# Two-layer transformer trunk with convolution, memory and differential attention, and MLPs

A Trainium2 kernel in Tile, and a series of changes to it. Each change is traced through the code, then its result is given.

The kernel keeps activations transposed, with features on the 128 partitions and 512 tokens along the free dimension, and runs a convolution layer and a differential-attention layer, each with memory attention and an MLP. Weights stream by DMA from `wall` into three `raw` slots, ScalarE and VectorE or GpSimd split each piece into a high and a low F32R part, and every `product` adds three TensorE matmuls in PSUM. PSUM is shared out as three `g` banks for the large products, one bank for head-norm sums and four `misc` banks for scores, transposes and small results. Head norms and attention are Python generators on a heap with a clock, which `drive` interleaves with the weight products, so the order of the code is fixed when the kernel is traced. Semaphores between engines and waits for free slots are generated from the recorded reads and writes of the tiles.

## The inputs

The reference program's inputs, by name, type and shape:

~~~text
x: float32 [1, 512, 1024]
mem: float32 [1, 256, 1024]
norm_mix: float32 [2, 1024]
norm_mlp: float32 [2, 1024]
a_w_in: float32 [1, 1024, 2560]
a_conv: float32 [1, 3, 768]
b_w_q: float32 [1, 1024, 1024]
b_q_norm: float32 [1, 64]
b_lam: float32 [1, 4, 64]
b_subln: float32 [1, 128]
kv_norm: float32 [1024]
w_kv: float32 [1024, 1536]
k_norm: float32 [64]
mem_norm: float32 [1024]
w_mem_kv: float32 [2, 1024, 512]
mem_q_norm: float32 [2, 64]
mem_k_norm: float32 [2, 64]
w_o: float32 [2, 1024, 1024]
w_up: float32 [2, 1024, 4096]
w_down: float32 [2, 4096, 1024]
~~~

## The kernel

This version passes the check below.

~~~python
import heapq
from contextlib import ExitStack
import numpy as np
import concourse.bass as bass
import concourse.tile as tile
from concourse import mybir
from concourse._compat import with_exitstack
F32 = mybir.dt.float32
F32R = mybir.dt.float32r
AF = mybir.ActivationFunctionType
ALU = mybir.AluOpType
AX = mybir.AxisListType
PSUM = bass.MemoryType.PSUM
P = 128
D = 1024
KT = D // P
S = 512
M = 256
NF = 4
CONV = 768
NH = 6
EPS = 1e-6
SUBLN_EPS = 1e-5
HSCALE = 0.125
LAM_INIT = 0.8 - 0.6 * float(np.exp(-0.3 * 1))
MASKED = -1.0e30
SHUF = [i + 8 if i < 8 else i - 8 if i < 16 else i for i in range(32)]
WO_A = (6, 7, 0, 1)
WO_B = (2, 3)
SEG = 4
AHEAD = 3
LO_ON_POOL = ("wo1",)
WARM = 9
SUMS, ROOTS, NEXT_ROOT, VT = 5, 8, 3, 2
MEM_LAG = 16
MEM_PACE = (10, 8, 5)
PACE = (4, 7, 4)
ROOT0 = 4
MEMA, MEMB = 2, 5
ROPE_INV = (1.0, 0.193922758102417, 0.03760603070259094, 0.00729266507551074, 0.001414213445968926,
            0.00027424818836152554, 5.3182957344688475e-05, 1.0313385246263351e-05)
LAYER_B = ([(0, t) for t in range(6)] + [(1, t) for t in range(5)] + [(2, t) for t in range(4)]
           + [(1, 5), (2, 4), (2, 5)])
WO1 = ([(d, k) for d in range(3) for k in WO_A] + [(d, k) for d in range(3) for k in WO_B]
       + [(d, k) for d in range(3, KT) for k in WO_A + WO_B])
WO2 = ([(d, 4) for d in range(6)] + [(d, 5) for d in range(6)]
       + [(d, 4) for d in range(6, KT)] + [(d, 5) for d in range(6, KT)])
def _unit_list():
    u = []
    u += [("qmA", t, KT) for t in range(2)]
    for m in range(NH):
        if m == MEMA:
            u += [("mkv", 0, t, KT) for t in range(4)]
        if m == MEMB:
            u += [("mkv", 1, t, KT) for t in range(4)]
        u += [("win", CONV + m * P, KT), ("win", 2 * CONV + m * P, KT), ("win", m * P, KT)]
    u += [("woA", d, KT) for d in range(KT)]
    def mlp(l):
        r = []
        for q in range(NF):
            r += [("up", l, q * KT + f, KT) for f in range(KT)]
            r += [("dn", l, q, d, KT) for d in range(KT)]
        return r
    u += mlp(0)
    u += [("qB", 768 + t * P, KT) for t in range(2)]
    for p, t in LAYER_B:
        if t < 4:
            u += [("qk" if t < 2 else "kk", p * P + (t % 2) * 64, KT)]
        else:
            u += [("kv", 768 + (2 * p + t - 4) * P, KT)]
    u += [("wo1", i, KT) for i in range(len(WO1) // KT)]
    u += [("wo2", i, KT) for i in range(len(WO2) // KT)]
    u += mlp(1)
    return u
UNITS = _unit_list()
OFFS = [0]
for _u in UNITS:
    OFFS.append(OFFS[-1] + P * P * _u[-1])
def _pack_weights(a_w_in, b_w_q, w_kv, w_mem_kv, w_o, w_up, w_down):
    wall = np.empty(OFFS[-1], np.float32)
    def cols(w, c0):
        return w[:, c0 : c0 + P].reshape(-1, P, P).transpose(1, 0, 2)
    for u, off in zip(UNITS, OFFS):
        kind = u[0]
        if kind == "qmA":
            b = cols(a_w_in[0], 3 * CONV + u[1] * P)
        elif kind == "win":
            b = cols(a_w_in[0], u[1])
        elif kind == "mkv":
            b = cols(w_mem_kv[u[1]], u[2] * P)
        elif kind == "woA":
            b = cols(w_o[0], u[1] * P)
        elif kind == "up":
            b = cols(w_up[u[1]], u[2] * P)
        elif kind == "dn":
            b = cols(w_down[u[1]][u[2] * D : (u[2] + 1) * D], u[3] * P)
        elif kind == "qB":
            b = cols(b_w_q[0], u[1])
        elif kind == "kv":
            b = cols(w_kv, u[1])
        elif kind in ("qk", "kk"):
            w = b_w_q[0] if kind == "qk" else w_kv
            c0 = u[1]
            b = cols(np.concatenate([w[:, c0 : c0 + 64], w[:, c0 + 384 : c0 + 448]], axis=1), 0)
        else:
            seq = (WO1 if kind == "wo1" else WO2)[u[1] * KT : (u[1] + 1) * KT]
            b = np.stack([w_o[1][k * P : (k + 1) * P, d * P : (d + 1) * P] for d, k in seq], axis=1)
        n = P * P * u[-1]
        wall[off : off + n] = np.ascontiguousarray(b).reshape(-1)
    return wall
C_MIX0, C_MIX1, C_MLP0, C_MLP1, C_KV, C_MEM = 0, 8, 16, 24, 32, 40
C_CONV = 48
C_QN, C_KN = 66, 68
C_MQ, C_MK = 70, 72
C_SUB = 74
C_LAM = 75
NCST = C_LAM + 256
def _pack_consts(norm_mix, norm_mlp, kv_norm, mem_norm, a_conv, b_q_norm, k_norm, mem_q_norm,
                 mem_k_norm, b_subln, b_lam):
    c = np.zeros((P, NCST), np.float32)
    for c0, g in ((C_MIX0, norm_mix[0]), (C_MIX1, norm_mix[1]), (C_MLP0, norm_mlp[0]),
                  (C_MLP1, norm_mlp[1]), (C_KV, kv_norm), (C_MEM, mem_norm)):
        c[:, c0 : c0 + 8] = g.reshape(8, P).T
    for j in range(3):
        c[:, C_CONV + j * 6 : C_CONV + j * 6 + 6] = a_conv[0][j].reshape(6, P).T
    partner = np.arange(64)
    partner[:8] += 8
    partner[8:16] -= 8
    for c0, g in ((C_QN, b_q_norm[0]), (C_KN, k_norm)):
        c[:, c0] = np.tile(g, 2)
        c[:, c0 + 1] = np.tile(g[partner], 2)
    for l in range(2):
        c[:, C_MQ + l] = np.tile(mem_q_norm[l], 2)
        c[:, C_MK + l] = np.tile(mem_k_norm[l], 2)
    c[:, C_SUB] = b_subln[0]
    c[:, C_LAM :] = b_lam[0].reshape(1, 256)
    return c
def _shape_consts():
    t = np.zeros((P, P + 512), np.float32)
    t[:, 0:128] = np.eye(P)
    for k in range(4):
        for r in (0, 32):
            t[r + 2 * k, 128 + k * P : 128 + k * P + 64] = 1.0
            t[r + 2 * k + 1, 128 + k * P + 64 : 128 + k * P + 128] = 1.0
    inv = np.array(ROPE_INV, np.float32)
    ang = (np.arange(S, dtype=np.float32)[None, :] * inv[:, None]).astype(np.float32)
    cos = np.cos(ang.astype(np.float64)).astype(np.float32)
    sin = np.sin(ang.astype(np.float64)).astype(np.float32)
    cs = np.zeros((P, 2, S), np.float32)
    cs[:, 0, :] = 1.0
    for b in (0, 64):
        cs[b : b + 8, 0] = cos
        cs[b + 8 : b + 16, 0] = cos
        cs[b : b + 8, 1] = -sin
        cs[b + 8 : b + 16, 1] = sin
    return t, cs
@with_exitstack
def trunk_kernel(ctx: ExitStack, tc: tile.TileContext, xT, memT, wall, cst, shp, csn, out):
    nc = tc.nc
    act, dve, pool, pe = nc.scalar, nc.vector, nc.gpsimd, nc.tensor
    nc.scalar.preload_act_table_set("natural_log_exp_and_others")
    def mk(name, bufs=1, space=None):
        kw = {"space": space} if space is not None else {}
        return ctx.enter_context(tc.tile_pool(name=name, bufs=bufs, **kw))
    cpool = mk("cpool")
    xpool = mk("xpool", 8)
    xspool = mk("xspool")
    hpool = mk("hpool", 8)
    qpool = mk("qpool", 16)
    ptpool = mk("ptpool")
    mpool = mk("mpool", 4)
    wpool = mk("wpool")
    tpool = mk("tpool")
    spool = mk("spool", 4)
    pg = mk("pg", 3, PSUM)
    pn = mk("pn", 1, PSUM)
    pm_ = mk("pm", 4, PSUM)
    ptr = po = psc = pm_
    halves = [(i, h) for i, u in enumerate(UNITS) for h in range((u[-1] + SEG - 1) // SEG)]
    side = next(i for i, u in enumerate(UNITS) if u[:2] == ("up", 1))
    j = halves.index((side, 0))
    halves[j : j + 4] = [(side, 0), (side + 1, 0), (side, 1), (side + 1, 1)]
    first = {h: n for n, h in enumerate(halves)}
    st = {"raw": {}, "w": {}, "dma": 0, "prep": 0}
    def dma_to(n, between=()):
        between = list(between)
        while st["dma"] <= min(n, len(UNITS) - 1):
            i = st["dma"]
            kind, nb = UNITS[i][0], UNITS[i][-1]
            r = wpool.tile([P, KT, P], F32, tag="raw", name="raw", bufs=3)
            src = wall[OFFS[i] : OFFS[i] + P * P * nb].rearrange("(p b n) -> p b n", p=P, n=P)
            step = SEG if i < 2 or kind in ("qB", "kv", "qk", "kk") else nb
            if step == nb:
                nc.sync.dma_start(out=r[:, :nb, :], in_=src)
            for b0 in range(0, nb, step):
                rs = r[:, b0 : min(nb, b0 + step), :]
                if step < nb:
                    nc.sync.dma_start(out=rs, in_=src[:, b0 : min(nb, b0 + step), :])
                    for f in between[:2]:
                        f()
                    between = between[2:]
                if kind in ("qB", "kv", "qk", "kk"):
                    g0 = C_MIX1 if kind in ("qB", "qk") else C_KV
                    pool.tensor_tensor(
                        out=rs, in0=rs,
                        in1=cs[:, g0 + b0 : g0 + b0 + step].unsqueeze(2).to_broadcast([P, step, P]),
                        op=ALU.mult)
            st["raw"][i] = r
            st["dma"] += 1
    def prep_to(n):
        while st["prep"] <= min(n, len(halves) - 1):
            i, h = halves[st["prep"]]
            dma_to(i + 1)
            r = st["raw"][i]
            b0, b1 = h * SEG, min(UNITS[i][-1], h * SEG + SEG)
            rs = r[:, b0:b1, :]
            wh = wpool.tile([P, SEG, P], F32R, tag="wh", name="wh", bufs=4)
            wl = wpool.tile([P, SEG, P], F32R, tag="wl", name="wl", bufs=4)
            n_ = b1 - b0
            act.activation(out=wh[:, :n_, :], in_=rs, func=AF.Copy)
            eng = pool if i == side or UNITS[i][0] in LO_ON_POOL else dve
            eng.tensor_tensor(out=wl[:, :n_, :], in0=rs, in1=wh[:, :n_, :].bitcast(F32), op=ALU.subtract)
            st["w"][(i, h)] = (wh, wl)
            st["prep"] += 1
    cur = {"u": 0}
    def weights(b):
        i, b = cur["u"] + b // KT, b % KT
        prep_to(first[(i, b // SEG)] + AHEAD)
        wh, wl = st["w"][(i, b // SEG)]
        return wh[:, b % SEG, :], wl[:, b % SEG, :]
    def product(ps, w, src, start=True, stop=True):
        (wh, wl), (xh, xl) = w, src
        pe.matmul(out=ps, lhsT=wh, rhs=xh, start=start, stop=False)
        pe.matmul(out=ps, lhsT=wh, rhs=xl, start=False, stop=False)
        pe.matmul(out=ps, lhsT=wl, rhs=xh, start=False, stop=stop)
    def gemm_pieces(ps, srcs, order=range(KT), step=1, cols=slice(None)):
        u = cur["u"]
        cur["u"] += cols.stop in (None, S)
        for j, b in enumerate(order):
            prep_to(first[(u, b // SEG)] + AHEAD)
            wh, wl = (w_[:, b % SEG, :] for w_ in st["w"][(u, b // SEG)])
            product(ps, (wh, wl), [x_[:, cols] for x_ in srcs[b]], j == 0, j == len(order) - 1)
            if j % step == step - 1:
                yield
    def gemm(*a, **k):
        for _ in gemm_pieces(*a, **k):
            pass
    clock = {"now": 0.0, "n": 0}
    tasks = []
    def later(delay, task):
        heapq.heappush(tasks, (clock["now"] + delay, clock["n"], task))
        clock["n"] += 1
    def next_task():
        due, _, task = heapq.heappop(tasks)
        clock["now"] = max(clock["now"], due)
        d = next(task, None)
        if d is not None:
            later(d, task)
    def drive(*units):
        for u in units:
            for _ in u:
                clock["now"] += 1
                while tasks and tasks[0][0] <= clock["now"]:
                    next_task()
    def finish_tasks(done=lambda: False):
        while tasks and not done():
            next_task()
    jobs = []
    def submit(squares, sums, lag=SUMS):
        jobs.append((squares, sums, lag))
        if len(jobs) == 1:
            later(0, serve())
    def serve():
        while jobs:
            squares, sums, lag = jobs[0]
            parts = squares()
            yield lag
            sums(parts)
            jobs.pop(0)
    def gbank():
        return pg.tile([P, S], F32, tag="g", name="g")
    def split(hi, lo, src):
        act.activation(out=hi, in_=src, func=AF.Copy)
        dve.tensor_tensor(out=lo, in0=src, in1=hi.bitcast(F32), op=ALU.subtract)
    cs = cpool.tile([P, C_LAM], F32, name="cs")
    sh = cpool.tile([P, 128], F32, name="sh")
    onesr = cpool.tile([P, 128], F32R, name="onesr")
    indr = cpool.tile([P, 134], F32R, name="indr")
    er = cpool.tile([64, 512], F32R, name="er")
    y2 = cpool.tile([64, S], F32R, name="y2")
    rope = cpool.tile([P, 2, 2, S], F32, name="rope")
    eps_c = cpool.tile([P, 2], F32, name="eps_c")
    lam_t = cpool.tile([P, 4], F32, name="lam_t")
    sub_g = cpool.tile([P, 1], F32, name="sub_g")
    def load_consts():
        pool.memset(eps_c[:, 0:1], EPS)
        pool.memset(eps_c[:, 1:2], SUBLN_EPS * P / D)
        pool.memset(indr.bitcast(F32), 0.0)
        pool.memset(indr[0:64, 6:7].bitcast(F32), 1.0 / 64)
        pool.memset(indr[64:128, 7:8].bitcast(F32), 1.0 / 64)
        nc.sync.dma_start(out=cs, in_=cst[:, 0:C_LAM])
    def load_shape_consts():
        ind = tpool.tile([64, 512], F32, tag="att", name="ind", bufs=2)
        pool.memset(y2.bitcast(F32), 0.0)
        nc.sync.dma_start(out=sh, in_=shp[:, 0:128])
        nc.sync.dma_start(out=ind, in_=shp[0:64, 128:640])
        act.activation(out=er, in_=ind, func=AF.Copy)
    def head_gains():
        for c0, f in ((C_QN, HSCALE), (C_KN, 1.0), (C_MQ, HSCALE), (C_MK, 1.0)):
            g = cs[:, c0 : c0 + 2]
            act.activation(out=g, in_=g, func=AF.Copy, scale=-0.5 * f)
    def lam_consts():
        lt = tpool.tile([P, S], F32, tag="ob", name="lt")
        nc.sync.dma_start(out=lt[:, 0:256], in_=cst[:, C_LAM:])
        for m, c0 in ((0, C_QN), (1, C_KN)):
            nc.sync.dma_start(out=rope[:, m], in_=csn)
            for j in range(2):
                act.activation(out=rope[:, m, j, :], in_=rope[:, m, j, :], func=AF.Copy, scale=cs[:, c0 + j : c0 + j + 1])
        lv = lt[:, 0:256].rearrange("p (a b d) -> p a b d", a=2, b=2)
        lp = lt[:, 256:384].rearrange("p (a d) -> p a d", a=2)
        dve.tensor_tensor(out=lp, in0=lv[:, :, 0, :], in1=lv[:, :, 1, :], op=ALU.mult)
        dve.tensor_reduce(out=lam_t[:, 0:2], in_=lp, axis=AX.X, op=ALU.add)
        act.activation(out=lam_t[:, 0:2], in_=lam_t[:, 0:2], func=AF.Exp)
        dve.tensor_tensor(out=lam_t[:, 2:3], in0=lam_t[:, 1:2], in1=lam_t[:, 0:1], op=ALU.subtract)
        dve.tensor_scalar(out=lam_t[:, 2:3], in0=lam_t[:, 2:3], scalar1=-LAM_INIT, scalar2=None, op0=ALU.add)
        dve.tensor_scalar(out=sub_g, in0=cs[:, C_SUB : C_SUB + 1], scalar1=(1.0 - LAM_INIT) * (P / D) ** 0.5, scalar2=-0.5, op0=ALU.mult, op1=ALU.mult)
    def rsqrt(ms, rows, w, eps, y, tag="r"):
        a = tpool.tile([P, S], F32, tag=tag + "a", name="ra")[:rows, :w]
        y0 = tpool.tile([P, S], F32, tag=tag + "y", name="ry")[:rows, :w]
        act.activation(out=y0, in_=ms, func=AF.Ln, bias=eps_c[:rows, eps : eps + 1])
        act.activation(out=y0, in_=y0, func=AF.Exp, scale=-0.5)
        dve.scalar_tensor_tensor(out=a, in0=ms, scalar=eps_c[:rows, eps : eps + 1], in1=y0, op0=ALU.add, op1=ALU.mult)
        dve.scalar_tensor_tensor(out=a, in0=a, scalar=-0.5, in1=y0, op0=ALU.mult, op1=ALU.mult)
        dve.scalar_tensor_tensor(out=y, in0=a, scalar=1.5, in1=y0, op0=ALU.add, op1=ALU.mult)
    def rsqrt_m2(ms, rows, w, eps, tag="r"):
        a = tpool.tile([P, S], F32, tag=tag + "a", name="ra")[:rows, :w]
        y0 = tpool.tile([P, S], F32, tag=tag + "y", name="ry")[:rows, :w]
        act.activation(out=y0, in_=ms, func=AF.Ln, bias=eps_c[:rows, eps : eps + 1])
        act.activation(out=y0, in_=y0, func=AF.Exp, scale=-0.5)
        act.activation(out=a, in_=y0, func=AF.Square)
        dve.scalar_tensor_tensor(out=a, in0=ms, scalar=eps_c[:rows, eps : eps + 1], in1=a, op0=ALU.add, op1=ALU.mult)
        dve.scalar_tensor_tensor(out=a, in0=a, scalar=-3.0, in1=y0, op0=ALU.add, op1=ALU.mult)
        return a
    def x_tile():
        return xpool.tile([P, S], F32, tag="x", name="x")
    x = [x_tile() for _ in range(KT)]
    nrm = {}
    def norm_tile(k, src, g0, w, hi, lo, squares=True):
        if g0 is None:
            split(hi, lo, src)
        else:
            g = cs[:, g0 + k : g0 + k + 1]
            act.activation(out=hi, in_=src, func=AF.Identity, scale=g)
            dve.scalar_tensor_tensor(out=lo, in0=src, scalar=g, in1=hi.bitcast(F32), op0=ALU.mult, op1=ALU.subtract)
        if squares:
            norm_square(k, src, w)
    def norm_square(k, src, w, eng=None, by=None, tags=("sqf",)):
        def square(out):
            if by is None:
                act.activation(out=out, in_=src, func=AF.Square)
            else:
                by.tensor_tensor(out=out, in0=src, in1=src, op=ALU.mult)
        if k == 0:
            nrm["acc"] = tpool.tile([P, S], F32, tag="vt", name="acc")
            square(nrm["acc"][:, :w])
        else:
            acc = nrm["acc"][:, :w]
            sq = tpool.tile([P, S], F32, tag=tags[k % len(tags)], name="sqf")[:, :w]
            square(sq)
            eng = eng or (dve if k == KT - 1 else pool)
            eng.tensor_tensor(out=acc, in0=acc, in1=sq, op=ALU.add)
    def norm_split(w, acc=None):
        acc = nrm["acc"] if acc is None else acc
        ah = tpool.tile([P, S], F32R, tag="sqh", name="ah")
        al = tpool.tile([P, S], F32R, tag="sql", name="al")
        split(ah[:, :w], al[:, :w], acc[:, :w])
        return ah, al
    def norm_root(parts, w, rstd):
        ah, al = parts
        ss = po.tile([P, S], F32, tag="misc", name="ss")
        pe.matmul(out=ss[:, :w], lhsT=onesr, rhs=ah[:, :w], start=True, stop=False)
        pe.matmul(out=ss[:, :w], lhsT=onesr, rhs=al[:, :w], start=False, stop=True)
        rsqrt(ss[:, :w], P, w, 0, rstd)
    def xs_tiles():
        h = [xspool.tile([P, S], F32R, tag=f"xh{k}", name=f"xh{k}") for k in range(KT)]
        l = [xspool.tile([P, S], F32R, tag=f"xl{k}", name=f"xl{k}") for k in range(KT)]
        return list(zip(h, l))
    def new_rstd():
        return tpool.tile([P, S], F32, tag="rstd", name="rstd")
    class HeadNorm:
        def __init__(self, n, dst, gains, done):
            self.n, self.t, self.qn = n, 0, []
            self.dst, self.gains, self.done = dst, gains, done
        def add(self, src, then=None):
            self.qn.append(src)
            def squares():
                sf = tpool.tile([P, S], F32, tag="sqf", name="sf")
                sh_ = tpool.tile([P, S], F32R, tag="sqh", name="sh_")
                sl = tpool.tile([P, S], F32R, tag="sql", name="sl")
                act.activation(out=sh_, in_=src, func=AF.Square)
                act.activation(out=sf, in_=src, func=AF.Square)
                dve.tensor_tensor(out=sl, in0=sf, in1=sh_.bitcast(F32), op=ALU.subtract)
                if then is not None:
                    then()
                return sh_, sl
            submit(squares, self.sums)
        def sums(self, parts):
            t = self.t
            if t == 0:
                self.ss = pn.tile([P, S], F32, tag="misc", name="hss")
            ind = indr[:, 6 - 2 * t : 6 - 2 * t + 128]
            pe.matmul(out=self.ss, lhsT=ind, rhs=parts[0], start=t == 0, stop=False)
            pe.matmul(out=self.ss, lhsT=ind, rhs=parts[1], start=False, stop=t == self.n - 1)
            self.t += 1
            if self.t == self.n:
                later(0, self.roots())
        def roots(self):
            y = rsqrt_m2(self.ss[:8, :], 8, S, 0)
            split(y2[0:8, :], y2[32:40, :], y)
            yield ROOTS
            for t, (qn, d, g) in enumerate(zip(self.qn, self.dst(), self.gains)):
                b = po.tile([P, S], F32, tag="misc", name="bc")
                pe.matmul(out=b, lhsT=er[:, t * P : (t + 1) * P], rhs=y2, start=True, stop=True)
                if g is None:
                    dve.tensor_tensor(out=qn, in0=qn, in1=b, op=ALU.mult)
                else:
                    dve.scalar_tensor_tensor(out=qn, in0=qn, scalar=cs[:, g : g + 1], in1=b, op0=ALU.mult, op1=ALU.mult)
                split(d[0], d[1], qn)
                yield NEXT_ROOT
            self.done()
    def qn_tile(layer):
        if layer == 0:
            return qpool.tile([P, S], F32, tag="q", name="qp")
        return xpool.tile([P, S], F32, tag="x", name="qp")
    def qkv_pair():
        return (qpool.tile([P, S], F32R, tag="q", name="qh"), qpool.tile([P, S], F32R, tag="q", name="ql"))
    def mkv_pair():
        return (mpool.tile([P, S], F32R, tag="m", name="mh"), mpool.tile([P, S], F32R, tag="m", name="ml"))
    def mem_queries(hn, srcs, rstd, layer):
        def one(t):
            ps = gbank()
            yield from gemm_pieces(ps, srcs)
            qn = qn_tile(layer)
            dve.tensor_tensor(out=qn, in0=ps, in1=rstd, op=ALU.mult)
            hn.add(qn)
        return [one(t) for t in range(2)]
    def mem_keys(hn, msrc, mrstd):
        ps = gbank()
        for t in range(2):
            yield from gemm_pieces(ps[:, t * M : (t + 1) * M], msrc, step=2)
        kn = qn_tile(0)
        mb = mrstd.unsqueeze(1).to_broadcast([P, 2, M])
        dve.tensor_tensor(out=kn.rearrange("p (t m) -> p t m", t=2), in0=ps.rearrange("p (t m) -> p t m", t=2), in1=mb, op=ALU.mult)
        hn.add(kn)
    def transposed(vt, blocks, dst):
        yield VT
        vp = po.tile([P, S], F32, tag="misc", name="vp")
        for a, b in blocks:
            pe.transpose(out=vp[:, a : a + P], in_=vt[:, b : b + P], identity=sh)
        split(dst[0], dst[1], vp)
    def mem_values(dst, msrc, mrstd):
        ps = gbank()
        for t in range(2):
            yield from gemm_pieces(ps[:, t * M : (t + 1) * M], msrc, step=2)
        mb = mrstd.unsqueeze(1).to_broadcast([P, 2, M])
        vt = tpool.tile([P, S], F32, tag="vt", name="vt")
        dve.tensor_tensor(out=vt.rearrange("p (t m) -> p t m", t=2), in0=ps.rearrange("p (t m) -> p t m", t=2), in1=mb, op=ALU.mult)
        later(0, transposed(vt, [((j * 2 + t) * P, t * M + j * P) for j in range(2) for t in range(2)], dst))
    def half_products(outs, q, k):
        for n, (a, b) in enumerate(((0, 0), (0, 1), (1, 0))):
            for m in range(2):
                pr = slice(m * 64, m * 64 + 64)
                pe.matmul(out=outs[m], lhsT=q[a][pr], rhs=k[b][pr], start=n == 0, stop=n == 2)
    def mem_attention(mq, mkk, mv, mixer, pace):
        def rest(T, hp, pr_):
            yield pace[1]
            th = ptpool.tile([P, 4, M], F32R, tag="p1h", name="mth")
            tl = ptpool.tile([P, 4, M], F32R, tag="p1l", name="mtl")
            for il in range(2):
                tp = ptr.tile([P, 4, P], F32, tag="misc", name="mtp")
                for h in range(2):
                    for j in range(2):
                        pe.transpose(out=tp[:, h * 2 + j, :], in_=pr_[:, h * 2 + il, j * P : (j + 1) * P], identity=sh)
                split(th[:, :, il * P : (il + 1) * P], tl[:, :, il * P : (il + 1) * P], tp)
            yield pace[2]
            ov = po.tile([P, 2, M], F32, tag="misc", name="mov")
            for h in range(2):
                c = 0
                for j in range(2):
                    vh, vl = (v_[:, (j * 2 + hp) * P : (j * 2 + hp + 1) * P] for v_ in mv)
                    for a_, b_ in ((vh, th), (vh, tl), (vl, th)):
                        pe.matmul(out=ov[:, h, :], lhsT=a_, rhs=b_[:, h * 2 + j, :], start=c == 0, stop=c == 5)
                        c += 1
            for h in range(2):
                pr = slice(h * 64, h * 64 + 64)
                tk = slice(T * M, (T + 1) * M)
                split(mixer[6 + hp][0][pr, tk], mixer[6 + hp][1][pr, tk], ov[pr, h, :])
        for T in range(2):
            for hp in range(2):
                sc = [psc.tile([P, 2, M], F32, tag="misc", name="msc") for _ in range(2)]
                for il in range(2):
                    i = 2 * T + il
                    half_products([sc[h][:, il, :] for h in range(2)], [t_[:, i * P : (i + 1) * P] for t_ in mq[hp]],
                                  [t_[:, hp * M : (hp + 1) * M] for t_ in mkk])
                nb = spool.tile([P, 4], F32, tag="nb", name="nb")
                sm = spool.tile([P, 4], F32, tag="sm", name="sm")
                for h in range(2):
                    dve.tensor_reduce(out=nb[:, 2 * h : 2 * h + 2], in_=sc[h], axis=AX.X, op=ALU.max, negate=True)
                pr_ = tpool.tile([P, 4, M], F32, tag="att", name="mp", bufs=2)
                for c in range(4):
                    act.activation(out=pr_[:, c, :], in_=sc[c // 2][:, c % 2, :], func=AF.Exp,
                                   bias=nb[:, c : c + 1], accum_out=sm[:, c : c + 1])
                dve.reciprocal(out=sm, in_=sm)
                dve.tensor_tensor(out=pr_, in0=pr_, in1=sm.unsqueeze(2).to_broadcast([P, 4, M]), op=ALU.mult)
                later(0, rest(T, hp, pr_))
                yield pace[0]
    def subln(ob, mx, c):
        w = c.stop - c.start
        def squares():
            sf = tpool.tile([P, S], F32, tag="saf", name="saf")
            sh_ = tpool.tile([P, S], F32R, tag="sqh", name="sah")
            sl = tpool.tile([P, S], F32R, tag="sql", name="sal")
            act.activation(out=sh_[:, :w], in_=ob[:, c], func=AF.Square)
            act.activation(out=sf[:, :w], in_=ob[:, c], func=AF.Square)
            dve.tensor_tensor(out=sl[:, :w], in0=sf[:, :w], in1=sh_[:, :w].bitcast(F32), op=ALU.subtract)
            return sh_, sl
        def sums(parts):
            ss = po.tile([P, S], F32, tag="misc", name="oss")
            pe.matmul(out=ss[:, :w], lhsT=onesr, rhs=parts[0][:, :w], start=True, stop=False)
            pe.matmul(out=ss[:, :w], lhsT=onesr, rhs=parts[1][:, :w], start=False, stop=True)
            y = rsqrt_m2(ss[:, :w], P, w, 1, tag="s")
            dve.scalar_tensor_tensor(out=ob[:, c], in0=ob[:, c], scalar=sub_g, in1=y, op0=ALU.mult, op1=ALU.mult)
            split(mx[0][:, c], mx[1][:, c], ob[:, c])
            out_done.add((id(mx), c.stop))
        submit(squares, sums)
    out_done = set()
    def diff_attention(p, qk, vv, mixer, done):
        obs, pts = {}, {}
        def rest(h, i, pm):
            yield PACE[1]
            T, il = divmod(i, 2)
            nj = 2 * T + 2
            if i == 0:
                obs[h] = tpool.tile([P, S], F32, tag="ob", name="ob")
                mixer[2 * p + h] = hid_pair() if p < 2 else qkv_pair()
            if il == 0:
                th = ptpool.tile([P, nj, M], F32R, tag=f"p{T}h", name="th")
                tl = ptpool.tile([P, nj, M], F32R, tag=f"p{T}l", name="tl")
                pool.memset(th[:, nj - 1, 0:P].bitcast(F32), 0.0)
                pool.memset(tl[:, nj - 1, 0:P].bitcast(F32), 0.0)
                pts[T] = th, tl
            th, tl = pts[T]
            ob = obs[h]
            tp = ptr.tile([P, 4, P], F32, tag="misc", name="tp")
            for j in range(i + 1):
                pe.transpose(out=tp[:, j, :], in_=pm[:, 0, j * P : (j + 1) * P], identity=sh)
            tk = slice(il * P, (il + 1) * P)
            split(th[:, 0 : i + 1, tk], tl[:, 0 : i + 1, tk], tp[:, 0 : i + 1, :])
            if il == 0:
                return
            yield PACE[2]
            while vv[h] is None:
                yield 1
            vh, vl = vv[h]
            o = po.tile([P, M], F32, tag="misc", name="o")
            c = 0
            for j in range(nj):
                for a_, b_ in ((vh, th), (vh, tl), (vl, th)):
                    pe.matmul(out=o, lhsT=a_[:, j * P : (j + 1) * P], rhs=b_[:, j, :],
                              start=c == 0, stop=c == 3 * nj - 1)
                    c += 1
            act.activation(out=ob[:, T * M : (T + 1) * M], in_=o, func=AF.Copy)
            if p == NH // 2 - 1 and h == 1:
                subln(ob, mixer[2 * p + h], slice(T * M, (T + 1) * M))
            elif i == 3:
                subln(ob, mixer[2 * p + h], slice(0, S))
        for h in range(2):
            for i in range(4):
                n = (i + 1) * P
                nn = max(n, 256)
                sc = [psc.tile([P, S], F32, tag="misc", name="sc") for _ in range(2)]
                half_products([t_[:, 0:nn] for t_ in sc], [t_[:, i * P : (i + 1) * P] for t_ in qk[h]],
                              [t_[:, 0:nn] for t_ in qk[2 + h]])
                nb = spool.tile([P, 2], F32, tag="nb", name="dnb")
                sm = spool.tile([P, 2], F32, tag="sm", name="dsm")
                for m in range(2):
                    dve.memset(sc[m][0:64, n - 64 : n], MASKED)
                    dve.tensor_reduce(out=nb[:, m : m + 1], in_=sc[m][:, 0:n], axis=AX.X, op=ALU.max, negate=True)
                pm = tpool.tile([P, 2, S], F32, tag="att", name="pm", bufs=2)
                for m in range(2):
                    act.activation(out=pm[:, m, 0:n], in_=sc[m][:, 0:n], func=AF.Exp,
                                   bias=nb[:, m : m + 1], accum_out=sm[:, m : m + 1])
                dve.reciprocal(out=sm, in_=sm)
                dve.tensor_tensor(out=sm[:, 1:2], in0=sm[:, 1:2], in1=lam_t[:, 2:3], op=ALU.mult)
                act.activation(out=pm[:, 0, 0:n], in_=pm[:, 0, 0:n], func=AF.Copy, scale=sm[:, 0:1])
                dve.scalar_tensor_tensor(out=pm[:, 0, 0:n], in0=pm[:, 1, 0:n], scalar=sm[:, 1:2], in1=pm[:, 0, 0:n],
                                         op0=ALU.mult, op1=ALU.add)
                later(0, rest(h, i, pm))
                yield PACE[0]
        done()
    def hid_pair():
        return (hpool.tile([P, S], F32R, tag="hh", name="hh"), hpool.tile([P, S], F32R, tag="hl", name="hl"))
    def mlp(l, xs, xs_next):
        rstd = new_rstd()
        parts = norm_split(S) if l == 0 else None
        for q in range(NF):
            hid = []
            ahead = {}
            for f in range(KT):
                if f in ahead:
                    ps = ahead[f]
                elif cur["u"] == side:
                    ps, ahead[1] = gbank(), gbank()
                    for _ in zip(gemm_pieces(ps, xs), gemm_pieces(ahead[1], xs)):
                        pass
                else:
                    ps = gbank()
                    gemm(ps, xs)
                if q == 0 and f == 0:
                    if parts is None:
                        for d in range(KT):
                            norm_square(d, x[d], S, tags=("sqf", "saf", "ob", "rp"))
                        parts = norm_split(S)
                    norm_root(parts, S, rstd)
                v = qpool.tile([P, S], F32, tag="q", name="v")
                a = qpool.tile([P, S], F32, tag="q", name="a")
                hh, hl = hid_pair()
                dve.scalar_tensor_tensor(out=v, in0=ps, scalar=0.0, in1=rstd, op0=ALU.max, op1=ALU.mult)
                act.activation(out=hh, in_=v, func=AF.Square)
                act.activation(out=a, in_=v, func=AF.Square)
                dve.tensor_tensor(out=hl, in0=a, in1=hh.bitcast(F32), op=ALU.subtract)
                hid.append((hh, hl))
            for d in range(KT):
                last = q == NF - 1 and xs_next is None
                for c in (slice(0, M), slice(M, S)) if last and d == KT - 1 else (slice(0, S),):
                    ps = gbank()
                    gemm(ps[:, c], hid, cols=c)
                    dve.tensor_tensor(out=x[d][:, c], in0=x[d][:, c], in1=ps[:, c], op=ALU.add)
                    if last:
                        nc.sync.dma_start(out=out[d * P : (d + 1) * P, c], in_=x[d][:, c])
                if q == NF - 1 and not last:
                    norm_tile(d, x[d], None, S, xs_next[d][0], xs_next[d][1])
    wu = pn.tile([P, S], F32, tag="misc", name="wu")
    wr = tpool.tile([P, S], F32R, tag="sqh", name="wr")
    pool.memset(onesr.bitcast(F32), 1.0 / D)
    pool.memset(wr.bitcast(F32), 0.0)
    for _ in range(WARM):
        pe.matmul(out=wu, lhsT=onesr, rhs=wr, start=True, stop=True)
    load_consts()
    dma_to(1, [lambda k=k: nc.sync.dma_start(out=x[k], in_=xT[k * P : (k + 1) * P, :]) for k in range(KT)])
    dma_to(2)
    load_shape_consts()
    mraw = [qpool.tile([P, 2, M], F32, tag="q", name="mraw") for _ in range(4)]
    for k2 in range(4):
        nc.sync.dma_start(out=mraw[k2], in_=memT[k2 * 2 * P : (k2 + 1) * 2 * P, :].rearrange("(k p) m -> p k m", p=P))
    xs = xs_tiles()
    for k in range(KT):
        norm_tile(k, x[k], C_MIX0, S, xs[k][0], xs[k][1], squares=False)
    for k in range(KT):
        norm_square(k, x[k], S, eng=dve, by=pool if k < 5 else None, tags=("sqf", "saf", "ob", "rp"))
    mixer = [hid_pair() for _ in range(KT)]
    rstd = new_rstd()
    parts = norm_split(S)
    head_gains()
    msrc = []
    for k2 in range(4):
        mh = qpool.tile([P, 2, M], F32R, tag="q", name="mxh")
        ml = qpool.tile([P, 2, M], F32R, tag="q", name="mxl")
        for kk in range(2):
            msrc.append((mh[:, kk, :], ml[:, kk, :]))
    mq, mkk, mvA = [], [], []
    def attend_A():
        later(0, mem_attention(mq, mkk[0], mvA[0], mixer, MEM_PACE))
    def dst_A():
        mq.extend(qkv_pair() for _ in range(2))
        mkk.append(mkv_pair())
        return mq + mkk
    hn = HeadNorm(3, dst_A, (C_MQ, C_MQ, C_MK), attend_A)
    q0, q1 = mem_queries(hn, xs, rstd, 0)
    next(q0)
    next(q0)
    for _ in range(3):
        next(q1)
        next(q1)
        next(q0)
        next(q0)
    next(q1)
    next(q1)
    def conv_unit(m):
        psc_ = psc.tile([P, S], F32, tag="misc", name="gsc") if m == 0 else gbank()
        yield from gemm_pieces(psc_, xs)
        ct = qn_tile(0)
        dve.tensor_tensor(out=ct, in0=psc_, in1=rstd, op=ALU.mult)
        psh = psc.tile([P, S], F32, tag="misc", name="gsc") if m == 0 else gbank()
        yield from gemm_pieces(psh, xs)
        u = qn_tile(0)
        dve.tensor_tensor(out=u, in0=psh, in1=rstd, op=ALU.mult)
        pool.tensor_tensor(out=u, in0=u, in1=ct, op=ALU.mult)
        w0, w1, w2 = (cs[:, C_CONV + j * 6 + m : C_CONV + j * 6 + m + 1] for j in range(3))
        act.activation(out=ct, in_=u, func=AF.Identity, scale=w2)
        dve.scalar_tensor_tensor(out=ct[:, 1:], in0=u[:, : S - 1], scalar=w1, in1=ct[:, 1:], op0=ALU.mult, op1=ALU.add)
        dve.scalar_tensor_tensor(out=ct[:, 2:], in0=u[:, : S - 2], scalar=w0, in1=ct[:, 2:], op0=ALU.mult, op1=ALU.add)
        psb = gbank()
        yield from gemm_pieces(psb, xs)
        dve.tensor_tensor(out=u, in0=psb, in1=rstd, op=ALU.mult)
        dve.tensor_tensor(out=u, in0=u, in1=ct, op=ALU.mult)
        split(mixer[m][0], mixer[m][1], u)
    c0 = conv_unit(0)
    for _ in range(ROOT0):
        next(c0)
    norm_root(parts, S, rstd)
    drive(q0, q1)
    mrstd = tpool.tile([P, M], F32, tag="mrstd", name="mrstd")
    def mem_norm():
        for k in range(KT):
            norm_tile(k, mraw[k // 2][:, k % 2, :], C_MEM, M, *msrc[k], squares=False)
            norm_square(k, mraw[k // 2][:, k % 2, :], M, eng=dve)
        return norm_split(M)
    mvA.append(mkv_pair())
    mkkB, mvB = mkv_pair(), mkv_pair()
    hnB = HeadNorm(1, lambda: [mkkB], (C_MK + 1,), lambda: None)
    drive(c0)
    submit(mem_norm, lambda parts: norm_root(parts, M, mrstd), MEM_LAG)
    for m in range(1, NH):
        if m == MEMA:
            drive(mem_keys(hn, msrc, mrstd), mem_values(mvA[0], msrc, mrstd))
        if m == MEMB:
            drive(mem_keys(hnB, msrc, mrstd), mem_values(mvB, msrc, mrstd))
        drive(conv_unit(m))
    finish_tasks()
    xs = xs_tiles()
    for d in range(KT):
        ps = gbank()
        gemm(ps, mixer, order=[6, 7, 0, 1, 2, 3, 4, 5])
        dve.tensor_tensor(out=x[d], in0=x[d], in1=ps, op=ALU.add)
        norm_tile(d, x[d], C_MLP0, S, xs[d][0], xs[d][1])
    lam_consts()
    xs_next = xs_tiles()
    mlp(0, xs, xs_next)
    xs = xs_next
    rstd = new_rstd()
    parts = norm_split(S)
    mixer = {k: hid_pair() for k in (6, 7)}
    mq = [qkv_pair() for _ in range(2)]
    hn = HeadNorm(2, lambda: mq, (C_MQ + 1,) * 2,
                  lambda: later(0, mem_attention(mq, mkkB, mvB, mixer, MEM_PACE)))
    q0, q1 = mem_queries(hn, xs, rstd, 1)
    for _ in range(KT):
        next(q0)
    norm_root(parts, S, rstd)
    drive(q0, q1)
    pairs = [{"v": [None, None]} for _ in range(NH // 2)]
    busy = [False]
    ready = []
    def attend(p=None):
        if p is not None:
            ready.append(p)
        if ready and not busy[0]:
            busy[0] = True
            p = ready.pop(0)
            def done():
                busy[0] = False
                attend()
            later(0, diff_attention(p, pairs[p]["qk"], pairs[p]["v"], mixer, done))
    def pair_norm(p):
        def dst():
            pairs[p]["qk"] = [hid_pair() if p == 0 or (p == 2 and t < 2) else qkv_pair() for t in range(4)]
            return pairs[p]["qk"]
        return HeadNorm(4, dst, (None,) * 4, lambda: attend(p))
    def qk_unit(p, t):
        c = pairs[p]
        if t == 0:
            c["hn"] = pair_norm(p)
        ps = gbank()
        yield from gemm_pieces(ps, xs)
        qn = qn_tile(1)
        dve.tensor_tensor(out=qn, in0=ps, in1=rstd, op=ALU.mult)
        def rotate():
            t2 = tpool.tile([P, S], F32, tag="rp", name="rp")
            dve.stream_shuffle(t2, qn, SHUF)
            pool.tensor_tensor(out=t2, in0=t2, in1=rope[:, t // 2, 1, :], op=ALU.mult)
            pool.tensor_tensor(out=qn, in0=qn, in1=rope[:, t // 2, 0, :], op=ALU.mult)
            pool.tensor_tensor(out=qn, in0=qn, in1=t2, op=ALU.add)
        c["hn"].add(qn, rotate)
    def v_unit(p, h):
        ps = gbank()
        yield from gemm_pieces(ps, xs)
        vt = tpool.tile([P, S], F32, tag="vt", name="vt")
        dve.tensor_tensor(out=vt, in0=ps, in1=rstd, op=ALU.mult)
        def store():
            v2 = mkv_pair() if p == 2 else qkv_pair()
            yield from transposed(vt, [(j * P, j * P) for j in range(4)], v2)
            pairs[p]["v"][h] = v2
        later(0, store())
    def wo1():
        ps = {}
        for n, (d, k) in enumerate(WO1):
            if k == WO_A[0]:
                ps[d] = gbank()
            finish_tasks(lambda: (k, S) in done_tiles())
            product(ps[d], weights(n), mixer[k], k == WO_A[0], k == WO_B[-1])
            if k == WO_B[-1]:
                x[d] = x_tile()
                act.activation(out=x[d], in_=ps[d], func=AF.Copy)
                pool.tensor_tensor(out=x[d], in0=x[d], in1=xs[d][0].bitcast(F32), op=ALU.add)
                pool.tensor_tensor(out=x[d], in0=x[d], in1=xs[d][1].bitcast(F32), op=ALU.add)
            yield
        cur["u"] += len(WO1) // KT
    def done_tiles():
        mem = {(6, S), (7, S)}
        return mem | {(k, c) for k in mixer for (i_, c) in out_done if i_ == id(mixer[k])}
    drive(*[qk_unit(p, t) if t < 4 else v_unit(p, t - 4) for p, t in LAYER_B], wo1())
    x_new = xs_tiles()
    banks = [None] * KT
    def wo2(n, cols):
        d, k = WO2[n]
        (wh, wl), (mh, ml) = weights(n), mixer[k]
        for c, (w_, x_) in enumerate(((wh, mh), (wl, mh), (wh, ml))):
            pe.matmul(out=banks[d][:, cols], lhsT=w_, rhs=x_[:, cols],
                      start=k == 4 and c == 0, stop=k == 5 and c == 2 and cols.stop == S)
    n = 0
    for d0, d1 in ((0, 6), (6, 8)):
        r = range(d1 - d0)
        finish_tasks(lambda: (4, S) in done_tiles())
        for d in range(d0, d1):
            banks[d] = po.tile([P, S], F32, tag="misc", name="gw") if 3 <= d < 6 else gbank()
            wo2(n, slice(0, S))
            n += 1
        finish_tasks(lambda: (5, M) in done_tiles())
        for i in r:
            wo2(n + i, slice(0, M))
        finish_tasks()
        for i in r:
            d = d0 + i
            wo2(n + i, slice(M, S))
            dve.tensor_tensor(out=x[d], in0=x[d], in1=banks[d], op=ALU.add)
            norm_tile(d, x[d], C_MLP1, S, x_new[d][0], x_new[d][1], squares=False)
        n += d1 - d0
    cur["u"] += len(WO2) // KT
    mlp(1, x_new, None)
_OUT = ((D, S), "float32")
def kernel(x, mem, norm_mix, norm_mlp, a_w_in, a_conv, b_w_q, b_q_norm, b_lam, b_subln,
           kv_norm, w_kv, k_norm, mem_norm, w_mem_kv, mem_q_norm, mem_k_norm,
           w_o, w_up, w_down):
    import concourse.bacc as _bacc
    import concourse.tile as _tile
    from concourse import mybir as _mybir
    from concourse.bass_utils import run_bass_kernel_spmd as _run
    f = lambda a: np.asarray(a)
    shp, csn = _shape_consts()
    data = {
        "xT": np.ascontiguousarray(f(x)[0].T),
        "memT": np.ascontiguousarray(f(mem)[0].T),
        "wall": _pack_weights(f(a_w_in), f(b_w_q), f(w_kv), f(w_mem_kv), f(w_o), f(w_up), f(w_down)),
        "cst": _pack_consts(f(norm_mix), f(norm_mlp), f(kv_norm), f(mem_norm), f(a_conv), f(b_q_norm),
                            f(k_norm), f(mem_q_norm), f(mem_k_norm), f(b_subln), f(b_lam)),
        "shp": shp,
        "csn": csn,
    }
    nc = _bacc.Bacc("TRN2", target_bir_lowering=False, num_devices=1)
    arrays, args = {}, []
    for name, a in data.items():
        arrays[f"in_{name}_dram"] = a
        args.append(nc.dram_tensor(f"in_{name}_dram", a.shape, _mybir.dt.from_np(a.dtype), kind="ExternalInput").ap())
    args.append(nc.dram_tensor("out_0_dram", _OUT[0], _mybir.dt.from_np(np.dtype(_OUT[1])), kind="ExternalOutput").ap())
    with _tile.TileContext(nc) as tc:
        trunk_kernel(tc, *args)
    r = _run(nc, [arrays], core_ids=[0])
    got = r.results[0]["out_0_dram"]
    return np.ascontiguousarray(got.T).reshape(1, S, D)
~~~

## The check

Each version is built for the chip and then run in the instruction-level simulator with its race detector on. The run must end, and the outputs must be finite and agree with the reference within bounds. A version can fail by a data race (a PSUM bank conflict among them), a semaphore race, a deadlock, NaN or inf, wrong values, a read of memory that it has not written, or a refusal by the build. The simulator fills memory that was never written with NaN and refuses most reads of bytes that still belong to an earlier tile. Tile gives a tile its slot at its first write; tiles of one tag take their slots in the order in which the code first writes them, while other ready work may be reordered; a deadlock over slots is found when the kernel is built.

## Change 1, to the kernel above

~~~diff
--- before.py
+++ after.py
@@ -147,8 +147,7 @@
     cos = np.cos(ang.astype(np.float64)).astype(np.float32)
     sin = np.sin(ang.astype(np.float64)).astype(np.float32)
     cs = np.zeros((P, 2, S), np.float32)
-    cs[:, 0, :] = 1.0
-    for b in (0, 64):
+    for b in range(0, P, 16):
         cs[b : b + 8, 0] = cos
         cs[b + 8 : b + 16, 0] = cos
         cs[b : b + 8, 1] = -sin
@@ -163,6 +162,7 @@
         kw = {"space": space} if space is not None else {}
         return ctx.enter_context(tc.tile_pool(name=name, bufs=bufs, **kw))
     cpool = mk("cpool")
+    dpool = mk("dpool", 1, bass.MemoryType.DRAM)
     xpool = mk("xpool", 8)
     xspool = mk("xspool")
     hpool = mk("hpool", 8)
~~~

The change writes the cos and sin rows of `_shape_consts` into every 16-row block of `cs`, instead of only at rows 0 and 64 over a fill of ones, and opens a DRAM pool `dpool` from which no tile is taken. Two things are to be checked: whether `csn` holds the factors each row needs under `SHUF` in `rotate`, and whether a pool without tiles builds.

`partner` moves only dimensions 0 to 15 of each 64-dimension head, and a `qk` or `kk` unit places two such heads at rows 0 to 63 and 64 to 127. `rotate` computes `qn` times `rope[..., 0, :]` plus the shuffled `qn` times `rope[..., 1, :]`. Rows outside 0 to 15 and 64 to 79 therefore need cos 1 and sin 0, so that they keep only their gain.

The loop `for b in range(0, P, 16)` now writes position factors at six further blocks, 96 rows. For rows 16 to 31, `SHUF[i]` is `i`, so row 16 receives its own value times cos minus sin. With `ROPE_INV[0]` equal to 1.0, token 1 gets 0.540 - 0.841 = -0.301 where 1 is needed, and row 24 gets 1.382. Rows 32 to 47 are swapped by the 32-way permute and mixed with neighbours they must not see. Both queries and keys carry these factors into `half_products`.

`dpool` names an accepted memory space, and no line calls `dpool.tile`, so it takes no slot and emits no instruction. It builds; the attention scores are wrong.

Verdict: it gives wrong values.

Result: the version gave wrong values.

~~~text
output 0 (1, 512, 1024): relative error 1.229e+00 (under 2e-2 is asked for); farthest at (0, 438, 163): 312.0816955566406 for -273.0980224609375
~~~

## Change 2, to the kernel above

~~~diff
--- before.py
+++ after.py
@@ -286,8 +286,8 @@
     sh = cpool.tile([P, 128], F32, name="sh")
     onesr = cpool.tile([P, 128], F32R, name="onesr")
     indr = cpool.tile([P, 134], F32R, name="indr")
-    er = cpool.tile([64, 512], F32R, name="er")
-    y2 = cpool.tile([64, S], F32R, name="y2")
+    er = cpool.tile([P, 512], F32R, name="er")
+    y2 = cpool.tile([P, S], F32R, name="y2")
     rope = cpool.tile([P, 2, 2, S], F32, name="rope")
     eps_c = cpool.tile([P, 2], F32, name="eps_c")
     lam_t = cpool.tile([P, 4], F32, name="lam_t")
@@ -300,10 +300,10 @@
         pool.memset(indr[64:128, 7:8].bitcast(F32), 1.0 / 64)
         nc.sync.dma_start(out=cs, in_=cst[:, 0:C_LAM])
     def load_shape_consts():
-        ind = tpool.tile([64, 512], F32, tag="att", name="ind", bufs=2)
+        ind = tpool.tile([P, 512], F32, tag="att", name="ind", bufs=2)
         pool.memset(y2.bitcast(F32), 0.0)
         nc.sync.dma_start(out=sh, in_=shp[:, 0:128])
-        nc.sync.dma_start(out=ind, in_=shp[0:64, 128:640])
+        nc.sync.dma_start(out=ind, in_=shp[:, 128:640])
         act.activation(out=er, in_=ind, func=AF.Copy)
     def head_gains():
         for c0, f in ((C_QN, HSCALE), (C_KN, 1.0), (C_MQ, HSCALE), (C_MK, 1.0)):
~~~

The change widens `er`, `y2` and the staging tile `ind` from 64 to 128 partitions and loads all 128 rows of the indicator columns of `shp`. Two things are to be checked: whether rows 64 to 127 of `er` and `y2` are written and add nothing to the `bc` matmul in `roots`, and whether `ind` still fits its shared `att` slot.

`_shape_consts` starts from `np.zeros((P, P + 512), np.float32)` and puts ones in the indicator columns only at rows 0 to 7 and 32 to 39. The DMA from `shp[:, 128:640]` fills all 128 rows of `ind`, and `act.activation(out=er, in_=ind, func=AF.Copy)` copies 128 rows into 128 rows. Rows 64 to 127 of `er` thus hold written zeros. `pool.memset(y2.bitcast(F32), 0.0)` covers the whole of `y2`, and the `split` in `roots` afterwards writes only `y2[0:8, :]` and `y2[32:40, :]`. The `bc` matmul contracts 128 rows, and rows 64 to 127 each add 0 times 0.

`ind` has 512 F32 columns, 2048 bytes per partition. The `att` slots are sized to their largest tile, `mp` or `pm`, at 1024 F32 columns or 4096 bytes. A tile of 64 partitions reserves its bytes on all 128 anyway, so none of the three tiles takes more SBUF. The activation is the only reader of `ind`, and after it the slot is free for the `mp` tiles.

Verdict: it passes the check.

Result: the version passed the check.

## Change 3, on top of change 2

~~~diff
--- before.py
+++ after.py
@@ -574,29 +574,34 @@
                 subln(ob, mixer[2 * p + h], slice(T * M, (T + 1) * M))
             elif i == 3:
                 subln(ob, mixer[2 * p + h], slice(0, S))
+        def softmax(h, i, sc):
+            n = (i + 1) * P
+            nb = spool.tile([P, 2], F32, tag="nb", name="dnb")
+            sm = spool.tile([P, 2], F32, tag="sm", name="dsm")
+            for m in range(2):
+                dve.memset(sc[m][0:64, n - 64 : n], MASKED)
+                dve.tensor_reduce(out=nb[:, m : m + 1], in_=sc[m][:, 0:n], axis=AX.X, op=ALU.max, negate=True)
+            pm = tpool.tile([P, 2, S], F32, tag="att", name="pm", bufs=2)
+            for m in range(2):
+                act.activation(out=pm[:, m, 0:n], in_=sc[m][:, 0:n], func=AF.Exp,
+                               bias=nb[:, m : m + 1], accum_out=sm[:, m : m + 1])
+            dve.reciprocal(out=sm, in_=sm)
+            dve.tensor_tensor(out=sm[:, 1:2], in0=sm[:, 1:2], in1=lam_t[:, 2:3], op=ALU.mult)
+            act.activation(out=pm[:, 0, 0:n], in_=pm[:, 0, 0:n], func=AF.Copy, scale=sm[:, 0:1])
+            dve.scalar_tensor_tensor(out=pm[:, 0, 0:n], in0=pm[:, 1, 0:n], scalar=sm[:, 1:2], in1=pm[:, 0, 0:n],
+                                     op0=ALU.mult, op1=ALU.add)
+            later(0, rest(h, i, pm))
         for h in range(2):
-            for i in range(4):
-                n = (i + 1) * P
-                nn = max(n, 256)
+            for group in ((0, 1), (2,), (3,)):
                 sc = [psc.tile([P, S], F32, tag="misc", name="sc") for _ in range(2)]
-                half_products([t_[:, 0:nn] for t_ in sc], [t_[:, i * P : (i + 1) * P] for t_ in qk[h]],
-                              [t_[:, 0:nn] for t_ in qk[2 + h]])
-                nb = spool.tile([P, 2], F32, tag="nb", name="dnb")
-                sm = spool.tile([P, 2], F32, tag="sm", name="dsm")
-                for m in range(2):
-                    dve.memset(sc[m][0:64, n - 64 : n], MASKED)
-                    dve.tensor_reduce(out=nb[:, m : m + 1], in_=sc[m][:, 0:n], axis=AX.X, op=ALU.max, negate=True)
-                pm = tpool.tile([P, 2, S], F32, tag="att", name="pm", bufs=2)
-                for m in range(2):
-                    act.activation(out=pm[:, m, 0:n], in_=sc[m][:, 0:n], func=AF.Exp,
-                                   bias=nb[:, m : m + 1], accum_out=sm[:, m : m + 1])
-                dve.reciprocal(out=sm, in_=sm)
-                dve.tensor_tensor(out=sm[:, 1:2], in0=sm[:, 1:2], in1=lam_t[:, 2:3], op=ALU.mult)
-                act.activation(out=pm[:, 0, 0:n], in_=pm[:, 0, 0:n], func=AF.Copy, scale=sm[:, 0:1])
-                dve.scalar_tensor_tensor(out=pm[:, 0, 0:n], in0=pm[:, 1, 0:n], scalar=sm[:, 1:2], in1=pm[:, 0, 0:n],
-                                         op0=ALU.mult, op1=ALU.add)
-                later(0, rest(h, i, pm))
-                yield PACE[0]
+                for i in group:
+                    c0, nn = (i * M, M) if i < 2 else (0, (i + 1) * P)
+                    half_products([t_[:, c0 : c0 + nn] for t_ in sc], [t_[:, i * P : (i + 1) * P] for t_ in qk[h]],
+                                  [t_[:, 0:nn] for t_ in qk[2 + h]])
+                for i in group:
+                    c0 = i * M if i < 2 else 0
+                    softmax(h, i, [t_[:, c0:] for t_ in sc])
+                    yield PACE[0]
         done()
     def hid_pair():
         return (hpool.tile([P, S], F32R, tag="hh", name="hh"), hpool.tile([P, S], F32R, tag="hl", name="hl"))
~~~

The change moves the softmax of `diff_attention` into a helper and computes the scores of query blocks 0 and 1 into the two halves of one pair of `sc` tiles. Two things are to be checked: whether block 0's scores survive block 1's `start=True` matmuls in the same bank, and whether the `misc` slots suffice while `sc` stays live across a `yield`.

A `sc` tile is 512 F32 columns, one 2 KiB bank; block 0 writes columns 0 to 255 and block 1 columns 256 to 511. `half_products` issues all six matmuls of block 0 before block 1's first `start=True`, and the bank-level dependencies recorded for the tile keep that order. The Trainium skill's page "PSUM — Partial Sum Buffer" states that matmuls complete in program order and that such a start clears the bank's written bits but not its data. No later matmul of the pair addresses columns 0 to 255, so block 0's finished sums stay. Through `t_[:, c0:]`, block 1 reads columns 256 to 511 and masks 448 to 511.

The `misc` tag has four slots, and the pair holds two across one `yield PACE[0]`. A task step between takes one `tp`, `o`, `oss`, `bc`, `vp` or `mov`, or two `msc` or `mtp`, and traces all their readers before yielding, so four suffice. The `gw` tiles wait for `(4, S)`, recorded at least 7 + 4 + 5 = 16 clock units after the first head's block 3 softmax. The second head's block 1 softmax comes 8 units after it, so they never meet a held pair.

Verdict: it passes the check.

Result: the version passed the check.

## Change 4, on top of change 3

~~~diff
--- before.py
+++ after.py
@@ -286,8 +286,8 @@
     sh = cpool.tile([P, 128], F32, name="sh")
     onesr = cpool.tile([P, 128], F32R, name="onesr")
     indr = cpool.tile([P, 134], F32R, name="indr")
-    er = cpool.tile([P, 512], F32R, name="er")
-    y2 = cpool.tile([P, S], F32R, name="y2")
+    er = cpool.tile([64, 512], F32R, name="er")
+    y2 = cpool.tile([64, S], F32R, name="y2")
     rope = cpool.tile([P, 2, 2, S], F32, name="rope")
     eps_c = cpool.tile([P, 2], F32, name="eps_c")
     lam_t = cpool.tile([P, 4], F32, name="lam_t")
@@ -300,10 +300,10 @@
         pool.memset(indr[64:128, 7:8].bitcast(F32), 1.0 / 64)
         nc.sync.dma_start(out=cs, in_=cst[:, 0:C_LAM])
     def load_shape_consts():
-        ind = tpool.tile([P, 512], F32, tag="att", name="ind", bufs=2)
+        ind = tpool.tile([64, 512], F32, tag="att", name="ind", bufs=2)
         pool.memset(y2.bitcast(F32), 0.0)
         nc.sync.dma_start(out=sh, in_=shp[:, 0:128])
-        nc.sync.dma_start(out=ind, in_=shp[:, 128:640])
+        nc.sync.dma_start(out=ind, in_=shp[0:64, 128:640])
         act.activation(out=er, in_=ind, func=AF.Copy)
     def head_gains():
         for c0, f in ((C_QN, HSCALE), (C_KN, 1.0), (C_MQ, HSCALE), (C_MK, 1.0)):
@@ -511,7 +511,8 @@
                     act.activation(out=pr_[:, c, :], in_=sc[c // 2][:, c % 2, :], func=AF.Exp,
                                    bias=nb[:, c : c + 1], accum_out=sm[:, c : c + 1])
                 dve.reciprocal(out=sm, in_=sm)
-                dve.tensor_tensor(out=pr_, in0=pr_, in1=sm.unsqueeze(2).to_broadcast([P, 4, M]), op=ALU.mult)
+                for c in range(4):
+                    act.activation(out=pr_[:, c, :], in_=pr_[:, c, :], func=AF.Copy, scale=sm[:, c : c + 1])
                 later(0, rest(T, hp, pr_))
                 yield pace[0]
     def subln(ob, mx, c):
@@ -586,7 +587,7 @@
                 act.activation(out=pm[:, m, 0:n], in_=sc[m][:, 0:n], func=AF.Exp,
                                bias=nb[:, m : m + 1], accum_out=sm[:, m : m + 1])
             dve.reciprocal(out=sm, in_=sm)
-            dve.tensor_tensor(out=sm[:, 1:2], in0=sm[:, 1:2], in1=lam_t[:, 2:3], op=ALU.mult)
+            dve.tensor_scalar(out=sm[:, 1:2], in0=sm[:, 1:2], scalar1=lam_t[:, 2:3], scalar2=None, op0=ALU.mult)
             act.activation(out=pm[:, 0, 0:n], in_=pm[:, 0, 0:n], func=AF.Copy, scale=sm[:, 0:1])
             dve.scalar_tensor_tensor(out=pm[:, 0, 0:n], in0=pm[:, 1, 0:n], scalar=sm[:, 1:2], in1=pm[:, 0, 0:n],
                                      op0=ALU.mult, op1=ALU.add)
~~~

The change returns `er`, `y2` and `ind` to 64 partitions, scales `pr_` in `mem_attention` by four ScalarE copies, and multiplies `sm[:, 1:2]` by `lam_t` through `tensor_scalar`. Two things are to be checked: whether column `c` of `sm` is the reciprocal sum belonging to `pr_[:, c, :]` when read, and whether `er` and `y2` retain every row the `bc` matmul needs.

In `mem_attention`, `nb[:, 2 * h : 2 * h + 2]` holds the negated maxima of the two halves of `sc[h]`. The `Exp` for `c` reads `sc[c // 2][:, c % 2, :]` with `nb[:, c : c + 1]`, writes `pr_[:, c, :]` and sums into `sm[:, c : c + 1]`. `dve.reciprocal(out=sm, in_=sm)` then inverts all four columns, and each ScalarE copy scales `pr_[:, c, :]` by `sm[:, c : c + 1]`. The recorded write of `sm` and read by ScalarE generate the wait between the engines. `rest` is queued after the four copies, so its transposes read scaled values. In `softmax`, `scalar1=lam_t[:, 2:3]` supplies one value per partition to the [128, 1] column `sm[:, 1:2]`, the same product as before.

The ones of `shp`'s indicator columns lie at rows 0 to 7 and 32 to 39, all inside `shp[0:64, 128:640]`. `split` in `roots` writes `y2[0:8, :]` and `y2[32:40, :]`, and the memset zeroes the other rows. `ind`, `er` and `y2` all span 64 partitions, so the copy matches and the `bc` matmul contracts 64 defined rows.

Verdict: it passes the check.

Result: the version passed the check.
